# A change to a kernel

A Trainium2 kernel in raw Bass. Each change is traced through the code before it is run; then its result is given, and at the end why.

## The inputs

From the reference program:

~~~python
D_MODEL = 1024
BATCH = 1
SEQ = 256
DEPTH = 2
EPS = 1e-6
ROPE_THETA = 500000.0
Q_BLOCK = 128
D_FF = 2816
NEG_BIG = -1e30
FORCE_SCORE = 1e9
A_HEADS = 6
A_Q_RANK = 192
A_KV_RANK = 128
A_NOPE = 64
A_ROPE = 32
A_V = 64
B_HEADS = 6
B_KV_GROUPS = 2
B_HPG = B_HEADS // B_KV_GROUPS
B_DH = 64
B_ROT = B_DH // 4
CMP_LEN = 32
CMP_STRIDE = 16
SLC_LEN = 64
SLC_TOPN = 16
WINDOW = 512
C_HEADS = 4
C_DH = 32
C_ROT = C_DH // 4
MIX_WIDTH = A_HEADS * A_V + B_HEADS * B_DH + C_HEADS * 2 * C_DH
A_COLS = A_Q_RANK + A_KV_RANK + A_ROPE
B_COLS = B_HEADS * B_DH + 6 * B_KV_GROUPS * B_DH + 3 * B_HEADS
C_COLS = 3 * C_HEADS * 2 * C_DH
IN_COLS = A_COLS + B_COLS + C_COLS
DEPTH_2 = 1
D_MIX = 2 * D_MODEL
D_SSD = D_MIX // 2
D_SC = D_MIX - D_SSD
SSD_HEADDIM = 64
SSD_HEADS = D_SSD // SSD_HEADDIM
SSD_GROUPS = 4
SSD_HPG = SSD_HEADS // SSD_GROUPS
SSD_STATE = 128
SSD_CONV = 4
D_XBC = D_SSD + 2 * SSD_GROUPS * SSD_STATE
CHUNK = 128
SC_GROUPS = 16
SC_CONV = 3
N_META = 16
TOP_K = 2
def setup_inputs(seed=0):
    out = dict(first_inputs(seed))
    for name, value in second_inputs(seed + 1).items():
        if name != "x":
            out[name + "_2"] = value
    return out
def setup_inputs(seed=0):
    import zlib
    import numpy as np
    out = dict(_drawn_inputs(seed))
    spreads = {}
    factors = {'mla_q_norm': 6.252,
     'mla_kv_norm': 6.299,
     'nsa_pe_k': 5.56,
     'diff_sub_norm': 3.485,
     'ssd_conv_b_2': 2.965,
     'ssd_norm_2': 3.706,
     'sc_norm_2': 3.328,
     'norm_ffn_2': 3.145,
     'router_group_b_2': 4.363,
     'router_expert_b_2': 4.185,
     'norm_final_2': 2.833}
    for name, (base, spread) in spreads.items():
        noise = np.random.default_rng([zlib.crc32(name.encode()), seed]).standard_normal(out[name].shape)
        drawn = base * np.exp(spread * noise) if base else spread * noise
        out[name] = jnp.asarray(drawn.astype(out[name].dtype))
    for name, factor in factors.items():
        out[name] = (out[name] * factor).astype(out[name].dtype)
    return out
~~~

## The kernel

This version passes the check below. Parts that the changes do not touch are left out, as marked.

~~~python
from contextlib import ExitStack
import numpy as np
import concourse.bass as bass
from concourse import mybir
F32 = mybir.dt.float32
F32R = mybir.dt.float32r
BF16 = mybir.dt.bfloat16
I32 = mybir.dt.int32
ALU = mybir.AluOpType
ACT = mybir.ActivationFunctionType
AX = mybir.AxisListType.X
P = 128
D = 1024
KT = D // P
T = 256
META = 16
TT = T + META
# ... lines 18 to 119 left out
def build(nc, a, out):
    ctx = ExitStack()
    with ctx:
# ... lines 123 to 131 left out
        UH = sb("UH", [P, KT, TT], F32R)
# ... lines 133 to 160 left out
        psum = ctx.enter_context(nc.psum_tensor("psum", [P, 8, 512], F32))
# ... lines 162 to 343 left out
        SEQ = slice(META, TT)
        CASTS = ((id_b, K_ID), (tri_b, K_TRI), (one_b, K_ONE), (maskT_b, K_MASKT))
        def late_norm_pool(pool, i):
            def fold(dst, src):
                pool.tensor_tensor(TMP[:, dst, SEQ], TMP[:, dst, SEQ], TMP[:, src, SEQ], ALU.add)
# ... lines 349 to 353 left out
            pool.tensor_tensor(TMP[:, 0:2, SEQ], TMP[:, 0:2, SEQ], TMP[:, 4:6, SEQ], ALU.add).then_inc(summed, 1)
        def late_norm_pe(pe, i):
            pe.wait_ge(consts_in, 32)
            pe.wait_ge(summed, i + 1)
            for k in range(2):
                mm = pe.matmul(psum[:, 6, SEQ], K[:, K_ONE], TMP[:, k, SEQ], start=(k == 0), stop=(k == 1))
            mm.then_inc(stat, 1)
        def late_norm_act(act, i, gain, free=None, unit=None):
            if free is not None:
                act.wait_ge(unit_used, free)
            for j in range(4):
                act.wait_ge(x_ready, 4 * i + (j + 1))
                for k in (2 * j, 2 * j + 1):
                    ins = act.activation(UH[:, k, SEQ], X[:, k, SEQ], ACT.Copy, scale=gain(k))
# ... lines 368 to 370 left out
            for half in range(2):
                k = slice(4 * half, 4 * half + 4)
                act.activation(TMP[:, k, SEQ], X[:, k, SEQ], ACT.Square).then_inc(squares, 1)
        def late_std_act(act, i):
            act.wait_ge(stat, i + 1)
            act.activation(STD[:, SEQ], psum[:, 6, SEQ], ACT.Sqrt, scale=1.0 / D, bias=eps[:, :]).then_inc(std, 1)
        def late_low(dve, i, j, gain):
            dve.wait_ge(u_high, 4 * i + (j + 1))
            for k in (2 * j, 2 * j + 1):
                ins = dve.scalar_tensor_tensor(out=UL[:, k, SEQ], in0=X[:, k, SEQ], scalar=gain(k), in1=UH[:, k, SEQ].bitcast(F32),
                                               op0=ALU.mult, op1=ALU.subtract)
            ins.then_inc(u_low, 1)
        def late_rstd(dve, i):
            dve.wait_ge(std, i + 1)
            dve.reciprocal(RSTD[:, SEQ], STD[:, SEQ])
# ... lines 386 to 388 left out
        RSTD2 = RSTD[:, SEQ].unsqueeze(1).to_broadcast([P, 2, T])
# ... lines 390 to 411 left out
        def mlp_pe(pe, f, i, g, c0):
            def projection(bank, g_, c, first, norm=False):
                s = c % 3
                unit_ready(pe, g_, c)
                for m in range(2):
                    if norm and m:
                        late_norm_pe(pe, i)
                    for k in range(KT):
# ... lines 420 to 422 left out
                        mm = mm3(pe, psum[:, bank, m * T:(m + 1) * T], high[s][:, w], low[s][:, w],
                                 UH[:, k, SEQ], UL[:, k, SEQ], start=(m == 0 and k == 0), stop=(k == KT - 1))
# ... lines 425 to 542 left out
        def mlp_residual(dve, f, g, c, i=None, gain=None):
            for j in range(4):
# ... lines 545 to 548 left out
                dve.scalar_tensor_tensor(out=X[:, 2 * j:2 * j + 2, SEQ], in0=two(psum[:, j, :]), scalar=0.5,
                                         in1=X[:, 2 * j:2 * j + 2, SEQ], op0=ALU.mult, op1=ALU.add).then_inc(x_ready, 1)
# ... lines 551 to 671 left out
        def mixer_pe(pe, l, g, i):
            def half_unit(j, m):
                s = (C1 + j) % 3
                for k in range(KT):
# ... lines 676 to 678 left out
                    mm = mm3(pe, psum[:, PROJ_BANK[j], m * T:(m + 1) * T], high[s][:, w], low[s][:, w],
                             UH[:, k, SEQ], UL[:, k, SEQ], start=(m == 0 and k == 0), stop=(k == KT - 1))
# ... lines 681 to 748 left out
            def out_part(k, ds_):
                u, m = OUT_OF[k]
                s = (C2 + u) % 3
                for d in ds_:
                    w = slice(m * D + d * P, m * D + d * P + P)
                    mm = mm3(pe, psum[:, d // 2, (d % 2) * T:(d % 2 + 1) * T], high[s][:, w], low[s][:, w],
                             UH[:, k, SEQ], UL[:, k, SEQ], start=(k == 0 and d % 2 == 0), stop=True)
# ... lines 756 to 936 left out
        def mixer_act(act, l, g):
# ... lines 938 to 952 left out
            def feature_high(k):
                act.wait_ge(PM.sem, PM.at(f"ot{k}", l))
                act.activation(UH[:, k, SEQ], psum[:, O_BANK, T:2 * T], ACT.Copy).then_inc(AM.sem, AM.inc(f"high{k}"))
            def out_high(mark, ready, k0, n, bank):
                act.wait_ge(PM.sem, PM.at(ready, l))
                act.activation(UH[:, k0:k0 + n, SEQ], psum[:, bank, 0:n * T].rearrange("p (k t) -> p k t", k=n), ACT.Copy)\
# ... lines 959 to 1072 left out
        def mixer_dve(dve, l, g, i):
# ... lines 1074 to 1138 left out
            def feature_low(k):
                dve.wait_ge(AM.sem, AM.at(f"high{k}", l))
                dve.tensor_tensor(UL[:, k, SEQ], psum[:, O_BANK, T:2 * T], UH[:, k, SEQ].bitcast(F32), ALU.subtract)\
                   .then_inc(DM.sem, DM.inc(f"low{k}"))
            def out_low(mark, ready, k0, n, bank):
                dve.wait_ge(AM.sem, AM.at(ready, l))
                dve.tensor_tensor(UL[:, k0:k0 + n, SEQ], psum[:, bank, 0:n * T].rearrange("p (k t) -> p k t", k=n),
                                  UH[:, k0:k0 + n, SEQ].bitcast(F32), ALU.subtract).then_inc(DM.sem, DM.inc(mark))
# ... lines 1147 to 1311 left out
            for j in range(4):
# ... lines 1313 to 1316 left out
                dve.tensor_tensor(X[:, 2 * j:2 * j + 2, SEQ], two(psum[:, j, :]), X[:, 2 * j:2 * j + 2, SEQ], ALU.add)\
# ... lines 1318 to 1414 left out
        def hybrid_pe(pe):
            def z_unit(c):
# ... lines 1417 to 1419 left out
                for n in range(2):
                    t = slice(META + n * P, META + n * P + P)
                    for kk in range(4):
# ... lines 1423 to 1427 left out
                        pe.matmul(dst, UH[:, k, t], high[s][:, w], start=(k == 0), stop=False, skip_group_check=True)
                        pe.matmul(dst, UL[:, k, t], high[s][:, w], start=False, stop=False, skip_group_check=True)
                        mm = pe.matmul(dst, UH[:, k, t], low[s][:, w], start=False, stop=(k == KT - 1), skip_group_check=True)
# ... lines 1431 to 1433 left out
            for k in range(KT):
                mm = pe.matmul(psum[:, 6, 0:T], GFE[:, k:k + 1].to_broadcast([P, P]), TMP[:, k, SEQ], start=(k == 0), stop=(k == KT - 1))
            mm.then_inc(QM.sem, QM.inc("stat"))
            pe.wait_ge(BM.sem, BM.at("m_n"))
            for k in range(KT):
                mm = pe.transpose(psum[:, 4, k * META:k * META + META], METAN[0:META, k * P:k * P + P], K[0:META, 0:META])
# ... lines 1440 to 1447 left out
            for n in range(2):
                mm = pe.matmul(psum[:, 7, n:n + 1], RSTD[0:1, META + n * P:META + n * P + P], K[0:1, K_ONE][:, 0:1],
# ... lines 1450 to 1585 left out
            for i in range(12):
# ... lines 1587 to 1602 left out
                for m in range(2):
                    for k in range(KT):
                        w = slice(k * 256 + m * P, k * 256 + m * P + P)
                        if kind == 2:
                            mm = mm3(pe, psum[:, pair, m * T:(m + 1) * T], high[s][:, w], low[s][:, w], UNH[:, k, SEQ], UNL[:, k, SEQ],
# ... lines 1608 to 1614 left out
            def to_tokens(k):
                pe.wait_ge(residual, k // 2 + 1)
                for n in range(2):
                    mm = pe.transpose(psum[:, 4 + 2 * n + k // 4, (k % 4) * P:(k % 4) * P + P],
                                      X[:, k, META + n * P:META + n * P + P], K[:, K_ID])
                if k == 3:
                    mm.then_inc(QM.sem, QM.inc("x_t0"))
                mm = pe.matmul(psum[0:20, 0, 0:T], WRG[:, k, :], X[:, k, SEQ], start=(k == 0), stop=(k == KT - 1))
                if k == KT - 1:
                    mm.then_inc(QM.sem, QM.inc("x_t1"))
            for u in range(8):
# ... lines 1626 to 1635 left out
                for d in range(KT):
                    for a_ in range(2):
                        k = 2 * r + a_
                        xh, xl = (UH[:, k, SEQ], UL[:, k, SEQ]) if k < 8 else (YH[:, k - 8, :], YL[:, k - 8, :])
# ... lines 1640 to 1652 left out
        def hybrid_act(act):
# ... lines 1654 to 1665 left out
            act.activation(YTOK[0:META, :], METAN[0:META, :], ACT.Square, accum_out=MSS[0:META, 0:1])
            act.drain()
            act.activation(MSS[0:META, 1:2], MSS[0:META, 0:1], ACT.Sqrt, scale=1.0 / D, bias=eps[0:META, :]).then_inc(BM.sem, BM.inc("m_std"))
            act.activation(WDTH[:, :, :], WDT[:, :, :], ACT.Copy).then_inc(BM.sem, BM.inc("wdt_h"))
            act.wait_ge(QM.sem, QM.at("stat"))
            act.activation(STD[:, SEQ], psum[:, 6, 0:T], ACT.Sqrt, scale=1.0 / D, bias=eps2[:, :]).then_inc(BM.sem, BM.inc("std"))
            act.wait_ge(EM.sem, EM.at("m_r"))
            act.activation(METAN[0:META, :], METAN[0:META, :], ACT.Copy, scale=MSS[0:META, 2:3]).then_inc(BM.sem, BM.inc("m_n"))
# ... lines 1674 to 1682 left out
            for k in range(KT):
                ins = act.activation(X[:, k, SEQ], X[:, k, SEQ], ACT.Copy, scale=GC[:, 48 + k:49 + k])
# ... lines 1685 to 1733 left out
            def y_high(n):
                act.wait_ge(QM.sem, QM.at(f"f{n}"))
                c0, w = CHUNKS[n]
                for b in range(2):
                    ins = act.activation(UH[:, 4 * b:4 * b + 4, c0:c0 + w],
# ... lines 1739 to 1822 left out
        def hybrid_dve(dve):
            dve.memset(DTX[:, :, :], 0.0)
            dve.wait_ge(BM.sem, BM.at("m_std"))
            dve.reciprocal(MSS[0:META, 2:3], MSS[0:META, 1:2]).then_inc(EM.sem, EM.inc("m_r"))
# ... lines 1827 to 1829 left out
            dve.reciprocal(RSTD[:, SEQ], STD[:, SEQ]).then_inc(EM.sem, EM.inc("rs"))
            dve.wait_ge(QM.sem, QM.at("meta_t"))
            dve.tensor_tensor(UN[:, :, 0:META], psum[:, 4, 0:P].rearrange("p (k t) -> p k t", k=KT),
                              GC[:, 56:64].unsqueeze(2).to_broadcast([P, KT, META]), ALU.mult)
            dve.drain()
            split_low(dve, G2, 2)
            for half in range(2):
                for k in range(4 * half, 4 * half + 4):
                    ins = dve.scalar_tensor_tensor(out=UN[:, k, SEQ], in0=X[:, k, SEQ], scalar=GG[:, k:k + 1], in1=RSTD[:, SEQ],
# ... lines 1839 to 1911 left out
            def y_low_of(n):
                dve.wait_ge(BM.sem, BM.at(f"uhy{n}"))
                c0, w = CHUNKS[n]
                for b in range(2):
                    ins = dve.tensor_tensor(UL[:, 4 * b:4 * b + 4, c0:c0 + w], psum[:, FEAT_B[b], :].rearrange("p (k t) -> p k t", k=4),
                                            UH[:, 4 * b:4 * b + 4, c0:c0 + w].bitcast(F32), ALU.subtract)
# ... lines 1918 to 1933 left out
            for i in range(12):
# ... lines 1935 to 1956 left out
                else:
                    dve.wait_ge(unit_used, used(G2, c))
                    dve.tensor_tensor(YSC[:, 2 * j:2 * j + 2, :], CV[:, :, SEQ], two(psum[:, pair, :]), ALU.mult).then_inc(EM.sem, EM.inc(f"sc{j}"))
# ... lines 1960 to 2019 left out
            for j in range(4):
# ... lines 2021 to 2024 left out
                dve.tensor_tensor(X[:, 2 * j:2 * j + 2, SEQ], two(psum[:, j, :]), X[:, 2 * j:2 * j + 2, SEQ], ALU.add).then_inc(residual, 1)
        def hybrid_pool(pool):
            pool.wait_ge(squares, 2 * N6 + 1)
            pool.tensor_tensor(FOLD[:, 0:2, :], TMP[:, 0:2, SEQ], TMP[:, 2:4, SEQ], ALU.add)
            pool.wait_ge(squares, 2 * N6 + 2)
            pool.tensor_tensor(FOLD[:, 2:4, :], TMP[:, 4:6, SEQ], TMP[:, 6:8, SEQ], ALU.add)
# ... lines 2031 to 2034 left out
            pool.tensor_tensor(X[:, :, SEQ], X[:, :, SEQ], H[:, 0:1, 0:T].to_broadcast([P, KT, T]), ALU.mult).then_inc(HM.sem, HM.inc("res"))
# ... lines 2036 to 2087 left out
        h_trans = sem("expert_h_transposed")
        selected = sem("expert_selected")
        gathered = sem("expert_gathered")
        ug_high = sem("expert_ug_high")
        ug_low = sem("expert_ug_low")
        w_gathered = sem("expert_w_gathered")
        y_high = sem("expert_y_high")
        y_low = sem("expert_y_low")
        scattered = sem("expert_scattered")
        added = sem("expert_added")
        final_sq = sem("final_squares")
        G_B, U_B, Y_B, T_B, W_B = 0, 1, 2, 4, 7
        GATHER_B = (5, 6)
        SCATTER_B = (2, 5)
        h_flat = H[:, :, :].rearrange("p m t -> p (m t)")[:, 0:DE]
        sg_flat = SG[:, :, :].rearrange("p m t -> p (m t)")[:, 0:DE]
        hh4 = HH[:, :, :].rearrange("p m t -> p (m t)")[:, 0:DE].rearrange("p (m s) -> p m s", m=4)
        hl4 = HL[:, :, :].rearrange("p m t -> p (m t)")[:, 0:DE].rearrange("p (m s) -> p m s", m=4)
        def halves(ap):
            return ap.rearrange("p (b f) -> p b f", b=2)
        def unit_of(j, kind, u):
            if kind < 2:
                return (4 if j else 0) + 6 * max(j - 1, 0) + 2 * kind + u
            return (8 + 6 * j if j < 3 else 22) + u
        def expert_order():
            for j in range(PER_GROUP):
                for kind in (0, 1):
                    for u in range(2):
                        yield j, kind, u
                if j:
                    yield j - 1, 2, 0
                    yield j - 1, 2, 1
            yield PER_GROUP - 1, 2, 0
            yield PER_GROUP - 1, 2, 1
        assert [unit_of(*x) for x in expert_order()] == list(range(PASS_UNITS))
        assert PASS_UNITS % RAWS == 0 and PASS_UNITS % SPLITS == 0
        def expert_high(act, q, g, e, free=None):
            act.wait_ge(raw_loaded[(e + 3) % RAWS], 48 * q + 16 * (e // RAWS + 1))
            act.wait_ge(unit_used, 3 * g + (EU + e) if free is None else free)
            act.activation(high_x[e % SPLITS][:, :], raw_x[(e + 3) % RAWS][:, :], ACT.Copy).then_inc(unit_high, 1)
        def expert_low(dve, g, e):
            dve.wait_ge(unit_high, 3 * g + (EU + e + 1))
            dve.tensor_tensor(low_x[e % SPLITS][:, :], raw_x[(e + 3) % RAWS][:, :], high_x[e % SPLITS][:, :].bitcast(F32),
                              ALU.subtract).then_inc(unit_low, 1)
        def expert_load(sp, group, j, kind, u):
            e = unit_of(j, kind, u)
            s = (e + 3) % RAWS
            if kind < 2:
                w = a[("expert_w_gate_2", "expert_w_up_2")[kind]]
                row = group * (PER_GROUP * D) + (j * D + u * 512)
                dst, src = raw_x[s][:, :].rearrange("p (k f) -> p k f", k=4), w[bass.ds(row, 512), :]
            else:
                row = group * (PER_GROUP * DE) + (j * DE + u * 256)
                dst, src = raw_x[s][:, :].rearrange("p (k f) -> p k f", k=2), a["expert_w_down_2"][bass.ds(row, 256), :]
            sp.dma_start(dst, src.rearrange("(k p) f -> p k f", p=P)).then_inc(raw_loaded[s], 16)
        def first_loads_sp(sp):
            sp.wait_ge(ssd_over, 1)
            sp.dma_start(GAINF[:, :], a["norm_ffn_2_row"].to_broadcast([P, D])).then_inc(gains_in, 16)
            sp.dma_start(GAINL[:, :], a["norm_final_2"].to_broadcast([P, D])).then_inc(gains_in, 16)
            for unit in list(expert_order())[0:5]:
                expert_load(sp, 0, *unit)
        def expert_sp(sp):
            order = list(expert_order())
            def load_some(q, group, units):
                g = G2 + q * (PASS_UNITS // 3)
                for unit in units:
                    sp.wait_ge(unit_low, 3 * g + (EU + unit_of(*unit) - RAWS + 4))
                    expert_load(sp, group, *unit)
            for e, c in ((5, EU - 2), (6, EU - 1), (7, EU - 1)):
                sp.wait_ge(unit_low, 3 * G2 + c + 4)
                expert_load(sp, 0, *order[e])
            with sp.Fori(0, GROUPS - 1) as q:
                load_some(q, q, order[RAWS:])
                load_some(q + 1, q + 1, order[:RAWS])
            load_some(GROUPS - 1, GROUPS - 1, order[RAWS:])
            sp.wait_ge(EM.sem, EM.at("plan"))
            extra = sp.value_load(PLAN[0:1, 0:1], min_val=0, max_val=1)
            group = sp.value_load(PLAN[0:1, 1:2], min_val=0, max_val=3)
            load_some(GROUPS, group, order[:AHEAD])
            with sp.If(extra > 0):
# ... lines 2168 to 2177 stand in the diff
            pe.matmul(psum[:, 2, 4:8], tri_b[:, :], OH[:, 1, :], start=False, stop=True, skip_group_check=True)
# ... lines 2179 to 2184 stand in the diff
                mm = pe.matmul(psum[:, 3, n * P:n * P + P], POS0[:, n:n + 1].to_broadcast([P, P]), K[:, K_ID],
                               start=(n == 0), stop=True, skip_group_check=True)
            mm.then_inc(QM.sem, QM.inc("position_b"))
        def router_act(act):
            act.wait_ge(QM.sem, QM.at("x_t0"))
            for n in range(2):
                ins = act.activation(XTK[:, n, 0:512], psum[:, 4 + 2 * n, :], ACT.Copy)
            ins.then_inc(BM.sem, BM.inc("xt0"))
            for n in range(2):
                act.activation((sg_flat, h_flat)[n], psum[:, 4 + 2 * n, :], ACT.Square, accum_out=SS[:, n, 0:1])
            expert_high(act, 0, G2, 0, used(G2, EU - 2))
            act.wait_ge(QM.sem, QM.at("x_t1"))
            for n in range(2):
                ins = act.activation((hh4, hl4)[n].rearrange("p m s -> p (m s)"), psum[:, 5 + 2 * n, :], ACT.Square, accum_out=SS[:, n, 1:2])
            ins.then_inc(BM.sem, BM.inc("ss"))
            act.wait_ge(EM.sem, EM.at("ss_sum"))
            act.activation(RS[:, 2:4], RS[:, 0:2], ACT.Sqrt, scale=1.0 / D, bias=eps[:, :]).then_inc(BM.sem, BM.inc("u_std"))
            for n in range(2):
                ins = act.activation(XTK[:, n, 512:D], psum[:, 5 + 2 * n, :], ACT.Copy)
            ins.then_inc(BM.sem, BM.inc("xt1"))
            expert_high(act, 0, G2, 1, used(G2, EU - 1))
            act.wait_ge(EM.sem, EM.at("g_sub"))
            act.activation(RT[:, :, 24:28], RT[:, :, 24:28], ACT.Exp).then_inc(BM.sem, BM.inc("g_exp"))
            evacuate_act(act, 0)
            expert_high(act, 0, G2, 2)
            act.wait_ge(EM.sem, EM.at("t_sub"))
            act.activation(RT[:, :, 84:85], RT[:, :, 84:85], ACT.Exp).then_inc(BM.sem, BM.inc("t_exp"))
        def router_dve(dve):
            def c(n, m=None):
                return RT[:, :, n:(n + 1 if m is None else m)]
            def wide(n):
                return c(n).to_broadcast([P, 2, 4])
            tie = K[:, K_TIE].unsqueeze(1).to_broadcast([P, 2, 4])
            def first_max(values, m, eq, m2, onehot):
                dve.tensor_reduce(c(m), values, AX, ALU.max)
                dve.drain()
                dve.tensor_tensor(c(eq, eq + 4), values, wide(m), ALU.is_ge)
                dve.drain()
                dve.tensor_tensor(c(eq, eq + 4), c(eq, eq + 4), tie, ALU.mult)
                dve.drain()
                dve.tensor_reduce(c(m2), c(eq, eq + 4), AX, ALU.max)
                dve.drain()
                return dve.tensor_tensor(c(onehot, onehot + 4), c(eq, eq + 4), wide(m2), ALU.is_equal)
            dve.wait_ge(gains_in, 32)
            dve.wait_ge(BM.sem, BM.at("xt0"))
            for n in range(2):
                dve.tensor_tensor(UTF[:, n, 0:512], XTK[:, n, 0:512], GAINF[:, 0:512], ALU.mult)
            expert_low(dve, G2, 0)
            dve.wait_ge(QM.sem, QM.at("x_t1"))
            dve.tensor_copy(LGT[0:20, :], psum[0:20, 0, 0:T]).then_inc(EM.sem, EM.inc("logits_t"))
            dve.wait_ge(BM.sem, BM.at("ss"))
            dve.tensor_tensor(RS[:, 0:2], SS[:, :, 0], SS[:, :, 1], ALU.add).then_inc(EM.sem, EM.inc("ss_sum"))
            dve.drain()
            dve.wait_ge(BM.sem, BM.at("u_std"))
            dve.reciprocal(RS[:, 0:2], RS[:, 2:4])
            dve.drain()
            dve.wait_ge(QM.sem, QM.at("router"))
            for n in range(2):
                dve.scalar_tensor_tensor(out=RT[:, n, 0:20], in0=psum[:, 1, n * 20:n * 20 + 20], scalar=RS[:, n:n + 1],
                                         in1=RB20[:, :], op0=ALU.mult, op1=ALU.add)
            dve.drain()
            first_max(c(0, 4), 20, 28, 22, 32)
            dve.drain()
            dve.tensor_copy(OH[:, :, :], c(32, 36)).then_inc(EM.sem, EM.inc("group"))
            dve.tensor_tensor(c(24, 28), c(0, 4), wide(20), ALU.subtract).then_inc(EM.sem, EM.inc("g_sub"))
            dve.tensor_tensor(c(108, 112), c(32, 36), K[:, K_IDX].unsqueeze(1).to_broadcast([P, 2, 4]), ALU.mult)
            dve.wait_ge(BM.sem, BM.at("xt1"))
            for n in range(2):
                dve.tensor_tensor(UTF[:, n, 512:D], XTK[:, n, 512:D], GAINF[:, 512:D], ALU.mult)
            dve.wait_ge(QM.sem, QM.at("counts"))
            dve.tensor_tensor(c(104, 108), psum[:, 2, 0:8].rearrange("p (n f) -> p n f", n=2), c(32, 36), ALU.mult)
            dve.tensor_scalar(PX[:, 0:4], psum[:, 2, 8:12], float(P), None, ALU.is_gt)
            dve.drain()
            dve.tensor_reduce(c(100), c(104, 108), AX, ALU.add)
            dve.tensor_reduce(c(102), c(108, 112), AX, ALU.add)
            dve.tensor_tensor(PX[:, 4:8], PX[:, 0:4], K[:, K_IDX], ALU.mult)
            dve.drain()
            dve.tensor_scalar(c(101), c(100), float(P), None, ALU.is_gt)
            dve.tensor_scalar(c(103), c(102), -1.0, float((GROUPS - 1) * P), ALU.mult, ALU.add)
            dve.scalar_tensor_tensor(out=c(104), in0=c(100), scalar=-1.0, in1=c(102), op0=ALU.add, op1=ALU.add)
# ... lines 2265 to 2325 left out
        def evacuate_act(act, q):
            for half in range(2):
                act.wait_ge(gathered, 2 * q + (half + 1))
                act.activation(UH[:, 4 * half:4 * half + 4, 0:P], psum[:, GATHER_B[half], :].rearrange("p (k s) -> p k s", k=4),
                               ACT.Copy).then_inc(ug_high, 1)
        def evacuate_dve(dve, q):
            for half in range(2):
                dve.wait_ge(ug_high, 2 * q + (half + 1))
                dve.tensor_tensor(UL[:, 4 * half:4 * half + 4, 0:P], psum[:, GATHER_B[half], :].rearrange("p (k s) -> p k s", k=4),
                                  UH[:, 4 * half:4 * half + 4, 0:P].bitcast(F32), ALU.subtract).then_inc(ug_low, 1)
# ... lines 2336 to 2346 left out
        def expert_pe(pe):
            passes = GROUPS + pe.value_load(PLAN[0:1, 0:1], min_val=0, max_val=1)
            def projection(bank, g, j, kind):
                for u in range(2):
# ... lines 2351 to 2353 left out
                    for kk in range(4):
                        k = 4 * u + kk
                        w = slice(kk * 512, kk * 512 + 512)
                        pe.matmul(psum[:, bank, :], UH[:, k, 0:P], high_x[s][:, w], start=(k == 0), stop=False)
                        pe.matmul(psum[:, bank, :], UL[:, k, 0:P], high_x[s][:, w], start=False, stop=False)
                        mm = pe.matmul(psum[:, bank, :], UH[:, k, 0:P], low_x[s][:, w], start=False, stop=(k == KT - 1))
# ... lines 2360 to 2508 left out
        def start_small_sp(sp):
            sp.wait_ge(mixer_free, LAYERS + 1)
            sp.dma_start(METAN[0:META, :], a["meta_tokens_2"]).then_inc(small2_in, 16)
# ... lines 2512 to 2530 left out
        def start_act_program(act):
# ... lines 2532 to 2542 left out
            for j in range(2):
                act.activation(X[:, 2 * j:2 * j + 2, SEQ], two(psum[:, 1 + j, :]), ACT.Copy).then_inc(x_ready, 1)
# ... lines 2545 to 2551 left out
        def start_dve_program(dve):
# ... lines 2553 to 2581 left out
            for j in range(2, 4):
                dve.tensor_copy(X[:, 2 * j:2 * j + 2, SEQ], two(psum[:, 1 + j, :])).then_inc(x_ready, 1)
# ... lines 2584 to 2706 left out
~~~

## The check

Each version is built for the chip and then run in the instruction-level simulator with its race detector on. The run must end, and the outputs must be finite and agree with the reference within bounds. A version can fail by a data race, a semaphore race, a deadlock, NaN or inf, wrong values, a read of memory that it has not written, or a refusal by the build. The simulator fills memory that was never written with NaN and refuses most reads of bytes that still belong to an earlier tile.

## Change 1, to the kernel above

~~~diff
--- before.py
+++ after.py
@@ -2168,10 +2168,15 @@
                 load_some(GROUPS, group, order[AHEAD:])
                 load_some(GROUPS + 1, group, order[:AHEAD])
         def router_pe(pe):
+            def beside(count):
+                for n in range(count):
+                    pe.matmul(psum[:, 3, 0:T], UH[:, n % KT, META:META + P], UH[:, n % KT, SEQ], start=True, stop=True)
+            beside(14)
             pe.wait_ge(EM.sem, EM.at("logits_t"))
             for n in range(2):
                 mm = pe.transpose(psum[:, 1, n * 20:n * 20 + 20], LGT[0:20, n * P:n * P + P], K[0:20, 0:20])
             mm.then_inc(QM.sem, QM.inc("router"))
+            beside(10)
             pe.wait_ge(EM.sem, EM.at("group"))
             pe.matmul(psum[:, 2, 0:4], tri_b[:, :], OH[:, 0, :], start=True, stop=True, skip_group_check=True)
             pe.matmul(psum[:, 2, 4:8], one_b[:, :], OH[:, 0, :], start=False, stop=False, skip_group_check=True)
@@ -2179,6 +2184,7 @@
             pe.matmul(psum[:, 2, 8:12], one_b[:, :], OH[:, 0, :], start=False, stop=False, skip_group_check=True)
             pe.matmul(psum[:, 2, 8:12], one_b[:, :], OH[:, 1, :], start=False, stop=True, skip_group_check=True)\
               .then_inc(QM.sem, QM.inc("counts"))
+            beside(24)
             pe.wait_ge(BM.sem, BM.at("xt1"))
             gather_pe(pe, 0)
             for n in range(2):
~~~

### Trace

1. The hunks, in order.
 - Hunk 1 adds `beside(count)` in `router_pe`. Each trip is one matmul into `psum[:, 3, 0:T]`, with stationary `UH[:, n % KT, META:META + P]` (columns 16 to 143) and moving `UH[:, n % KT, SEQ]` (columns 16 to 271). `beside(14)` precedes the `logits_t` wait and `beside(10)` precedes the `group` wait.
 - Hunk 2 adds `beside(24)` after the `counts` increment and before the `xt1` wait.
 - No semaphore, tile or allocation is added.

2. Operand legality. `UH` is `[P, KT, TT]` in F32R. A trip has K=128, M=128, N=256, and its output is 256 fp32, or 1024 bytes, half of one 2 KiB bank. `z_unit` already takes `UH[:, k, t]` with a width-128 `t` as stationary, and `mm3` takes `UH[:, k, SEQ]` as moving. Both operands start at partition 0 and share one dtype. The output is an F32 PSUM slice, the only memory TensorE writes.

3. Index runs. For `beside(14)`, n=0 gives k=0, n=7 gives k=7, n=8 gives k=0, and n=13 gives k=5. For `beside(10)` the last k is 1. For `beside(24)` there are three full rounds ending at k=7. Columns end at 16+256=272=TT. No index leaves the tensor.

4. Were all those `UH` bytes written, and seen by PE? `y_high(n)` writes `UH[:, 4 * b:4 * b + 4, c0:c0 + w]` for both b. The output projection in `hybrid_pe` reads `UH[:, k, SEQ]` for every k below 8. That projection feeds `two(psum[:, j, :])`, whose DVE add increments `residual`, on which `to_tokens` waits. PE therefore already consumed these exact columns before `router_pe`. The `CHUNKS` values and the projection's waits are left out, but the new reads cover the projection's own range.

5. Does anything overwrite `UH` while the new matmuls read it? The next printed writer is `evacuate_act(act, 0)`, writing `UH[:, 4 * half:4 * half + 4, 0:P]`, which overlaps columns 16 to 127. It first runs `act.wait_ge(gathered, 2 * q + (half + 1))`, that is 1 and then 2. Those increments come from gather work, and `gather_pe(pe, 0)` is issued after `beside(24)`. The Trainium skill's TensorE page says MATMULs start and complete in program order, so a gather matmul's increment implies that all 48 added reads are done. The body of `gather_pe` is left out, but it stands behind the added code in the PE queue. The overlap is ordered.

6. Bank 3 before the first trip: can DVE still be reading the hybrid's projection there? The j=3 residual add reads `psum[:, 3, :]` and then increments `residual` to 4. `to_tokens(7)` has `pe.wait_ge(residual, k // 2 + 1)` with 7 // 2 + 1 = 4. It also carries the `x_t1` increment, without which DVE never produces `logits_t`. So `to_tokens(7)` must precede `router_pe` in the PE queue, and `beside(14)` follows it. The read of bank 3 is complete by the first overwrite.

7. Bank 3 during the router. ACT reads banks 4 and 6 for `x_t0`, and 5 and 7 for `x_t1`. DVE reads bank 0 for `LGT`, bank 1 for the router scores and bank 2 for the counts. None is bank 3, so ACT or DVE work running alongside does not collide by the printed lines. The gather uses banks 5 and 6.

8. Could junk left in bank 3 reach the positions? The position matmuls write `psum[:, 3, n * P:n * P + P]` with `start=(n == 0)`. Trip n=0 clears the whole bank's written bits and overwrites columns 0 to 127; n=1 finds clear bits on 128 to 255 and overwrites. Every column that `beside` wrote, 0 to 255, is replaced before `position_b` increments. The reader after `position_b` is left out, but it cannot sensibly read bank 3 earlier.

9. Accumulation groups. Each added matmul has `start=True, stop=True` and leaves no group open. The open group at `psum[:, 2, 4:8]` is in bank 2, whose bits a bank-3 start does not clear; it also gets no added matmul inside it, since `beside(10)` ends before it and `beside(24)` follows its stop.

10. Waits. No increment moves: `router` stays on the transpose and `counts` on the last bank-2 matmul. The added instructions wait on nothing, so they can only delay PE. `logits_t`, `group` and `xt1` come from engines that need nothing new.

11. Weighing. The results of `beside` are discarded, and only PE time changes. The riskiest access is the bank-3 overwrite against DVE's last residual read, closed by the `residual` wait at 4; next is the `UH` read against `evacuate_act`, closed by `gathered`. Some risk remains in unseen aliases of `UH`. The forecast is a pass.

Verdict before the run: it passes the check (chance of passing: 90 in 100).

### Result

The version passed the check. It also gave the right result on a Trainium2 chip.

## Why change 1 passed

A near version read memory that it had not written, or went out of bounds:

~~~text
RuntimeError: Attempt to read data for sbuf tensor UH (id: 17) accessed memory that's partially uninitialized
~~~

From that version to this one:

~~~diff
--- before.py
+++ after.py
@@ -2171,5 +2171,5 @@
             def beside(count):
                 for n in range(count):
-                    pe.matmul(psum[:, 3, 0:T], UH[:, n % KT, 0:P], UH[:, n % KT, SEQ], start=True, stop=True)
+                    pe.matmul(psum[:, 3, 0:T], UH[:, n % KT, META:META + P], UH[:, n % KT, SEQ], start=True, stop=True)
             beside(14)
             pe.wait_ge(EM.sem, EM.at("logits_t"))
~~~

The place nearest to breaking is the stationary operand's column range. Every printed write of `UH` that comes before the router either names `SEQ` (columns 16 to 271) or, in `y_high`, `c0:c0 + w`, whose `CHUNKS` values are left out. The only printed writer that names columns 0 to 15 is `evacuate_act`, with `0:P`. It waits on `gathered`, and `gather_pe(pe, 0)` is issued after all three `beside` calls.

The passing line reads `UH[:, n % KT, META:META + P]`, columns 16 to 143, inside `SEQ`. These columns were read as `UH[:, k, SEQ]` by the output projection whose sums feed `residual`.

The near version differs in one slice, `UH[:, n % KT, 0:P]`, and the run refused it: "sbuf tensor UH (id: 17) accessed memory that's partially uninitialized". The message names no columns, but the passing version reads columns 16 to 271 for the same `k` without that error, so the unwritten bytes lie in columns 0 to 15, the only ones that the near version adds. The word "partially" fits them beside the 112 written columns 16 to 127. The deciding rule, that a matmul's read of never-written bytes fails, comes from the check's description and the message.

The junk sums in bank 3 are harmless: the position matmuls restart that bank with `start=(n == 0)` and overwrite columns 0 to 255.

The trace in hindsight. Step 4 decided it: the added reads stay within the `SEQ` columns that the output projection had already consumed. It did not set out that columns 0 to 15 had no printed writer before `evacuate_act`, the edge the near version crossed. Recounted: 14 + 10 + 24 = 48 matmuls, columns 16 to 143 and 16 to 271, `residual` at 4.

Step 4 leaned on the left-out `CHUNKS` and projection waits. Step 5 leaned on the unseen body of `gather_pe`. Step 8 guessed that the reader after `position_b` "cannot sensibly read bank 3 earlier". The passing check leaves no failure on these points in the simulator, and the chip run also gave the right result.

To carry over. When added filler matmuls read an existing buffer, list which columns earlier instructions wrote before the first new read, and compare both operands' slices with that list; here an offset of `META` separated written columns from unwritten ones.
